# A change to a kernel

A Trainium2 kernel in raw Bass. Each change is traced through the code before it is run; then its result is given, and at the end why.

## The inputs

From the reference program:

~~~python
D_MODEL = 1024
BATCH = 1
SEQ = 256
DEPTH = 2
HEAD_DIM = 64
CHUNK = 64
FOX_HEADS = 4
FOX_BLOCK = 128
GLA_HEADS = 4
GLA_LOWRANK = 16
GLA_TAU = 16.0
RET_HEADS = 4
ROPE_THETA = 10000.0
SSD_HEADS = 8
SSD_GROUPS = 2
SSD_STATE = 64
SSD_CONV = 4
SSD_INNER = SSD_HEADS * HEAD_DIM
SSD_CONV_CH = SSD_INNER + 2 * SSD_GROUPS * SSD_STATE
FOX_W = FOX_HEADS * HEAD_DIM
GLA_W = GLA_HEADS * HEAD_DIM
RET_W = RET_HEADS * HEAD_DIM
N_BRANCH = 4
FFN_HIDDEN = ((8 * D_MODEL + 3 * 256 - 1) // (3 * 256)) * 256
NORM_EPS = 1e-6
IN_SPLITS = (FOX_W, FOX_W, FOX_W, FOX_HEADS,
             GLA_W, GLA_W, GLA_W, GLA_LOWRANK, GLA_W,
             RET_W, RET_W, RET_W, RET_W,
             SSD_INNER, SSD_CONV_CH, SSD_HEADS,
             N_BRANCH * D_MODEL)
N_IN = sum(IN_SPLITS)
N_BRANCHES = 4
BRANCH_WIDTH = D_MODEL // N_BRANCHES
MOBA_HEADS = 4
MOBA_HEAD_DIM = BRANCH_WIDTH // MOBA_HEADS
MOBA_BLOCK = 256
MOBA_TOPK = 3
Q_BLOCK = 128
CONV_WIDTH = 3
DIFF_HEADS = 4
def setup_inputs(seed=0):
    out = dict(first_inputs(seed))
    for name, value in second_inputs(seed + 1).items():
        if name != "x":
            out[name + "_2"] = value
    return out
def setup_inputs(seed=0):
    import zlib
    import numpy as np
    out = dict(_drawn_inputs(seed))
    spreads = {}
    factors = {'fox_qn': 3.825,
     'fox_kn': 5.695,
     'gla_norm': 2.858,
     'ret_norm': 2.851,
     'ssd_conv_b': 3.059,
     'diff_lambda_2': 2.89,
     'ssd_norm': 2.985,
     'diff_subln_g_2': 3.668,
     'pool_scale_2': 2.999,
     'ffn_norm_g_2': 2.861}
    for name, (base, spread) in spreads.items():
        noise = np.random.default_rng([zlib.crc32(name.encode()), seed]).standard_normal(out[name].shape)
        drawn = base * np.exp(spread * noise) if base else spread * noise
        out[name] = jnp.asarray(drawn.astype(out[name].dtype))
    for name, factor in factors.items():
        out[name] = (out[name] * factor).astype(out[name].dtype)
    return out
~~~

## The kernel

This version passes the check below. Parts that the changes do not touch are left out, as marked.

~~~python
import math
from contextlib import ExitStack
import numpy as np
import concourse.bass as bass
from concourse import mybir
F32 = mybir.dt.float32
F32R = mybir.dt.float32r
I32 = mybir.dt.int32
U32 = mybir.dt.uint32
U16 = mybir.dt.uint16
ALU = mybir.AluOpType
ACT = mybir.ActivationFunctionType
AX = mybir.AxisListType.X
P = 128
D = 1024
S = 256
KT = D // P
NT = S // P
# ... lines 19 to 26 left out
FB = 256
RAW = 6
# ... lines 29 to 31 left out
U1 = dict(fq=0, fk=256, fv=512, gq=768, gk=1024, gv=1280, gr=1536, rq=1792, rk=2048, rv=2304, rg=2560, z=2816, xbc=3328)
# ... lines 33 to 56 left out
    at = 0
# ... lines 58 to 62 left out
    return np.eye(P, dtype=np.float32)
# ... lines 64 to 92 left out
                   twice(v["fox_qn"]), twice(v["fox_kn"]), taps(v["ssd_conv_w"]), cols(v["ssd_conv_b"]), none(2)]),
# ... lines 94 to 100 left out
    at, out = 0, []
# ... lines 102 to 125 left out
    J = wa.shape[1] // FB
# ... lines 127 to 144 left out
        for pos, m in enumerate(column_chunks(v["w_in_2"][l], W2RUNS)):
# ... lines 146 to 152 left out
G1 = {
    0: [("narrow", [0])], 1: [("nt", [1]), ("zg", [2])],
# ... lines 155 to 164 stand in the diff
G2 = {
    2: [("aqk", [0, 1])], 3: [(f"as{h}", [h]) for h in range(4)], 5: [(f"at{h}", [h]) for h in range(4)],
    6: [("cx", [0, 1])], 7: [(("yT", 0), [2])], 8: [("pl", [0])], 9: [(("yT", 2), [2])],
# ... lines 168 to 173 stand in the diff
    return i + 1 if k[0] == "mix1" else 1 + sum(p < q for q in Y_AT if Y_AT[q] == i for p in Y_AT)
# ... lines 175 to 178 left out
def program(nc, a, out, stop=99):
    ctx = ExitStack()
    with ctx:
# ... lines 182 to 187 left out
        def sb(name, shape, dtype=F32, at=None):
            size = int(np.prod(shape[1:])) * 4
            if at is None:
                at = top[0]
                top[0] += size + (-size) % 32
                assert top[0] <= base + room, (name, top[0] - base, room)
            return nc.alloc_sbuf_tensor_at(name, shape, dtype, offset=at)
# ... lines 195 to 203 left out
        g_at = top[0]
# ... lines 205 to 210 left out
        gprod = sb("gprod", [P, NT, FB], at=u_at + 6144)
        planes = sb("planes", [P, NT, 2 * FB], U16, at=u_at + 12288)
        planes_t = sb("planes_t", [P, NT, 4, P], U16, at=u_at + 14336)
        gturn = sb("gturn", [P, NT, 2, P], at=u_at + 28672)
# ... lines 215 to 225 left out
        hrow = sb("hrow", [P, NT, D], at=g_at)
        rope_t = sb("rope_t", [P, 3, NT, 8, 32], at=g_at + 8192)
        sq = sb("sq", [P, NT, 512], at=g_at + 16384)
# ... lines 229 to 234 stand in the diff
        ident_t = sb("ident_t", [P, P])
# ... lines 236 to 256 left out
        E = sb("E", [P, 6, 256])
# ... lines 258 to 266 left out
        kq = sb("kq", [P, 4, 2, S], F32R)
        dx = sb("dx", [P, 2, NT, S], at=kq_at + 4096)
        eq_at = top[0]
        eq = sb("eq", [P, 2, 512], F32R)
# ... lines 271 to 294 left out
        ybT = sb("ybT", [P, 2, S], at=u_at + 4 * 2560)
# ... lines 296 to 339 left out
        bank = [ctx.enter_context(nc.psum_tensor(f"bank{i}", [P, 512], F32)) for i in range(8)]
        X = [4, 5, 6, 7]
# ... lines 342 to 348 left out
        free = [sem(f"bank_free{i}") for i in range(8)]
# ... lines 350 to 369 left out
        planes_out, planes_in = sem("planes_out"), [sem(f"planes_in{t}") for t in range(NT)]
        gturn_ready, glo_done = sem("gated_turned"), sem("gated_lo")
# ... lines 372 to 383 left out
        slot_in, xg_in, y_out, rows_back, x_summed = (sem(n) for n in
# ... lines 385 to 391 stand in the diff
                     moba_exp=4, moba_p=4, conv_in=1, dif_exp=8, dif_p=4, kq2_hi=4, y_split=1, d_ss=1, d_rstd=1, y_dif=1, y_conv=1,
                     y_hi_b=4, merged_b=8, whole_b=4, m_hi_b=4)
        T = {name: sem(name) for name in STEPS}
        def at(name, l, n=1):
# ... lines 396 to 401 stand in the diff
        def up_banks(k, n, br):
            if k[0] == "mix1":
# ... lines 404 to 409 left out
        def branch_of(j):
            n, kt = divmod(j, 10)
# ... lines 412 to 431 left out
        for k in phases:
# ... lines 433 to 438 left out
            if k[0] in ("mix1", "mix2"):
                nb, groups, ny = (16, G1, 5) if k[0] == "mix1" else (13, G2, 4)
                for pos in range(2 * nb):
# ... lines 442 to 447 left out
                    if k[0] == "mix2" and pos in UP_AT:
                        br = UP_AT[pos]
                        for n in range(2):
# ... lines 451 to 457 stand in the diff
                            claim((k, "up", n, br), *up_banks(k, n, br), streamed=True)
                    for j in range(4 * ny):
# ... lines 460 to 467 left out
            else:
# ... lines 469 to 489 left out
                else:
                    for j in range(J):
                        for t in range(NT):
                            claim((k, "U", j), 2 * (j % 2) + t, streamed=True)
# ... lines 494 to 499 stand in the diff
# ... lines 500 to 502 left out
        READY = dict(zip(phases, XREADY))
        NEXT = dict(zip(phases, phases[1:]))
        def gated(j):
# ... lines 506 to 511 stand in the diff
            return USE[key, b] + 1
# ... lines 513 to 516 left out
        def yrow(k, kt, part):
            if k[0] == "mix2" and kt > 1:
                return yrows[kt // 2 - 1][part][:, kt % 2, :]
            return (xhi, xlo)[part][:, 8 + kt if kt < 2 else kt - 2, :]
# ... lines 521 to 526 left out
        def walk(eng, J, u0, tr, u1, dn, middle=None, late=lambda: None):
# ... lines 528 to 555 left out
        def job_walk(eng, J, first, last, u0, tr, u1, dn, behind, late, after=lambda j: None):
# ... lines 557 to 594 left out
        def _(sp):
            def fetch_first():
                for i in range(4):
                    w = slice(512 * i, 512 * i + 512)
                    sp.dma_start(raw[:, 0, w], a["wdense"][0][:, w]).then_inc(first_in[i] if i < 3 else raw_full[0], 16)
                sp.dma_start(wsm[:, :, :, :].rearrange("p l k n -> p (l k n)"), a["narrow"]).then_inc(narrow_loaded, 16)
                sp.dma_start(gw2[0:16, :, :], a["gla_w2"].rearrange("l r n -> r l n")).then_inc(narrow_loaded, 16)
            def fetch(c, src, e=0, per=0):
# ... lines 603 to 609 stand in the diff
                if c == 2:
                    sp.dma_start(cst[:, :], a["cst"]).then_inc(cst_loaded, 16)
                if c == 0:
# ... lines 613 to 623 stand in the diff
            def job(e, expert, before):
# ... lines 625 to 628 left out
            sp.wait_ge(routed, 1)
# ... lines 630 to 647 left out
        def _(pe):
# ... lines 649 to 704 left out
            def transposes_to(key, b, srcs):
                pe.wait_ge(free[b], use(key, b))
                for i, src in enumerate(srcs):
                    last = tr(bank[b][:, i * P:(i + 1) * P], src)
                last.then_inc(full[b], 1)
# ... lines 710 to 758 left out
            def attend1(k, pos):
# ... lines 760 to 814 left out
                elif pos in (8, 9):
                    for h in (0, 1) if pos == 8 else (2, 3):
                        pe.wait_ge(T["fox_p"], at("fox_p", l, h + 1))
                        transposes_to((k, f"ft{h}"), X[h], [Pm[:, h, i * P:i * P + P] for i in range(3)])
                elif pos == 10:
                    for h in range(4):
# ... lines 821 to 834 stand in the diff
                        scores(hs, slice(0, P), lambda h, a: kq[strip(h), a, h // 2, 0:P], lambda h, b: kq[strip(h), 2 + b, h // 2, 0:P], True, False)
                        scores(hs, slice(P, 2 * P), lambda h, a: eq[strip(h), a, h // 2 * P:h // 2 * P + P],
                               lambda h, b: eq[strip(h), b, 256 + h // 2 * P:256 + h // 2 * P + P], True, False)
                        scores(hs, slice(2 * P, 3 * P), lambda h, a: kq[strip(h), a, h // 2, P:2 * P],
                               lambda h, b: kq[strip(h), 2 + b, h // 2, P:2 * P], True, True)
                elif pos == 14:
# ... lines 841 to 843 left out
                    values_across((k, "go"), X[0], lambda h: Pm[:, h, :], U1["gv"])
# ... lines 845 to 853 stand in the diff
                    for h in range(4):
                        pe.wait_ge(free[X[h]], ev((k, f"rs{h}"), X[h]))
# ... lines 856 to 863 stand in the diff
                        scores(hs, slice(0, 2 * P), lambda h, a: kq[strip(h), a, h // 2, 0:P], lambda h, b: kq[strip(h), 2 + b, h // 2, :], True, False)
                        scores(hs, slice(2 * P, 3 * P), lambda h, a: kq[strip(h), a, h // 2, P:2 * P],
                               lambda h, b: kq[strip(h), 2 + b, h // 2, P:2 * P], True, True)
# ... lines 867 to 875 stand in the diff
                    scores((2, 3), slice(0, 2 * P), lambda g, a: kq[strip(g), a, 0, 0:P], lambda g, b: kq[strip(g), b, 1, :], True, False)
                    scores((2, 3), slice(2 * P, 3 * P), lambda g, a: kq[strip(g), a, 0, P:2 * P], lambda g, b: kq[strip(g), b, 1, P:2 * P], True, False)
# ... lines 878 to 980 left out
            def mixer(k):
# ... lines 982 to 1012 left out
                def branches():
                    c = c0 + 2 * nb
                    for j in range(4 * ny):
                        n, br, kt = branch_of(j)
# ... lines 1017 to 1020 left out
# ... lines 1021 to 1027 stand in the diff
                            b = bank[banks[t]][:, :]
# ... lines 1029 to 1038 left out
                for pos in range(2 * nb):
# ... lines 1040 to 1060 left out
                    if not first and pos in UP_AT:
# ... lines 1062 to 1070 stand in the diff
                    branches()
                c = c0 + 2 * nb + ny
# ... lines 1073 to 1253 left out
        def _(act):
# ... lines 1255 to 1259 left out
            def go(dst, src, f, **kw):
                return nc.scalar.activation(dst, src, f, **kw)
# ... lines 1262 to 1340 left out
            def evac(key, b, dst, src, f=ACT.Copy, **kw):
                go(dst, src, f, **kw).then_inc(free[b], 1)
            def gemm_out(k, n):
# ... lines 1344 to 1346 left out
                for t in range(NT):
# ... lines 1348 to 1350 left out
                    else:
                        o = (n - mixb) * 512
                        evac((k, "gemm", n), b, gates[:, t, o:o + 512], bank[b][:, :], ACT.Tanh,
                             scale=nstat[:, 6 + t:7 + t])
            def wait_full(key, b):
                act.wait_ge(full[b], fl(key, b))
# ... lines 1357 to 1359 left out
            def conv_gate(l, i):
                if i > 0:
                    act.wait_ge(T["xbc"], at("xbc", l, i))
                act.wait_ge(T["conv_out"], at("conv_out", l, i + 1))
                go(ctanh[:, :, :], E[:, 2 * i:2 * i + 2, :], ACT.Tanh).then_inc(T["conv_tanh"], 1)
            def round_kq(k, key, i, b, scale):
                wait_full((k, key), b)
# ... lines 1367 to 1372 stand in the diff
                    act.wait_ge(rows_out, 16)
# ... lines 1374 to 1392 left out
                    go(strips(0)[:, :, 1:3, :], z[:, :, 260:268].rearrange("p t (r j) -> p t r j", r=2), ACT.Copy).then_inc(T["z_hi"], 1)
# ... lines 1394 to 1409 left out
                elif pos in (8, 9):
                    h = 1 if pos == 8 else 3
# ... lines 1412 to 1432 stand in the diff
                    go(tg[:, :, :], u[:, :, U1["rg"]:U1["rg"] + 256], ACT.Tanh, scale=0.5).then_inc(T["gate_tanh"], 1)
                    for h in (0, 1):
                        go(decay_tile(h), C("rel"), ACT.Exp, scale=LOG_GAMMA[h]).then_inc(T["ret_decay"], 1)
                elif pos == 18:
                    for h in (2, 3):
                        act.wait_ge(free[X[h - 2]], ev((k, f"rs{h - 2}"), X[h - 2]))
                        go(decay_tile(h), C("rel"), ACT.Exp, scale=LOG_GAMMA[h]).then_inc(T["ret_decay"], 1)
                elif pos == 20:
                    act.wait_ge(T["br_ss"], at("br_ss", l, 2))
# ... lines 1442 to 1452 stand in the diff
                elif pos in (24, 27):
# ... lines 1454 to 1496 left out
            def round_y(k, i):
# ... lines 1498 to 1510 stand in the diff
                for i in (2 * half, 2 * half + 1):
                    b = mbank(k, i)
                    wait_full((k, "mT", i), b)
                    go(mhi[:, 2 * i:2 * i + 2, :], bank[b][:, :].rearrange("p (j t) -> p j t", j=2), ACT.Copy,
                       scale=0.5).then_inc(T["m_hi" if k[0] == "mix1" else "m_hi_b"], 1)
            def mixer(k):
                c0, l = CH[k], k[1]
                first = k[0] == "mix1"
                nb, work, ny = (16, work1, 5) if first else (13, work2, 4)
# ... lines 1520 to 1549 left out
            def feed_forward(k, J):
                c0 = CH[k]
                def up_done(j, it, c):
                    conv(c0 + c + 2, it)
                    for t in range(NT):
                        act.wait_ge(w_used, c0 + c + 1 + 6 * it)
                        go(silu[:, t, :], bank[gbank(j, t)][:, 0:FB], ACT.Silu, scale=nstat[:, 4 + t:5 + t]).then_inc(silu_done, 1)
# ... lines 1557 to 1563 stand in the diff
                            act.wait_ge(full[b], fl((k, "T", j), b))
                            src = bank[b][:, 0:FB].rearrange("p (a b) -> p a b", a=2)
                        go(gated(j)[0][:, :, t, :], src, ACT.Copy).then_inc(ghi_done, 1)
                walk(act, J, lambda j, it, c: conv(c0 + c + 2, it) if c else None, turn, up_done, lambda j, it, c: conv(c0 + c + 2, it))
            def gathered(k, e):
                for i in range(2):
                    b = 2 + i
                    act.wait_ge(full[b], fl((k, "gather"), b) + JF[b] * e)
                    go(xhi[:, 4 * i:4 * i + 4, 0:P], bank[b][:, :].rearrange("p (m n) -> p m n", m=4), ACT.Copy).then_inc(gather_hi, 1)
# ... lines 1573 to 1652 left out
        def _(dve):
# ... lines 1654 to 1739 left out
            def wait_full(key, b):
                dve.wait_ge(full[b], fl(key, b))
# ... lines 1742 to 1806 left out
                V.scalar_tensor_tensor(out=xx, in0=ctanh[:, :, :], scalar=1.0, in1=xx, op0=ALU.add, op1=ALU.mult).then_inc(T["xbc"], 1)
            def split_kq(k, key, n, i, b, scale=None):
                dve.wait_ge(T["kq_hi"], at("kq_hi", k[1], n))
                h, src = kq[:, i].rearrange("p a b -> p (a b)").bitcast(F32), bank[b][:, :]
                dst = kq[:, i + 1].rearrange("p a b -> p (a b)")
                if scale is None:
                    V.tensor_tensor(dst, src, h, ALU.subtract).then_inc(free[b], 1)
                else:
                    V.scalar_tensor_tensor(out=dst, in0=src, scalar=scale, in1=h, op0=ALU.mult, op1=ALU.subtract).then_inc(free[b], 1)
# ... lines 1816 to 1823 left out
            def work1(k, pos):
# ... lines 1825 to 1857 left out
                    V.tensor_tensor(q, q, bc(small[:, 0:16].rearrange("p (t h) -> p t h", t=2), HD), ALU.mult).then_inc(T["fox_qn"], 1)
# ... lines 1859 to 1863 left out
                                    strips(0)[:, :, 1:3, :].bitcast(F32), ALU.subtract).then_inc(T["z_lo"], 1)
# ... lines 1865 to 1869 left out
                elif pos in (6, 7):
                    for h in (0, 1) if pos == 6 else (2, 3):
                        maxima((k, f"fs{h}"), X[h], h, Pm[:, h, :], C("mask", P, P), C("mask"))
                    if pos == 6:
# ... lines 1874 to 1879 left out
                            last = V.tensor_tensor(E[:, e, :], E[:, e, :], v, ALU.mult) if o == "gk" else \
                                V.scalar_tensor_tensor(out=E[:, e, :], in0=E[:, e, :], scalar=0.125, in1=v, op0=ALU.mult, op1=ALU.mult)
                        last.then_inc(T["gla_prod"], 1)
                    normalised((0, 1) if pos == 6 else (2, 3), Pm, "fox_exp", "fox_p", l)
                elif pos in (8, 9):
                    h = 0 if pos == 8 else 2
# ... lines 1886 to 1902 stand in the diff
                elif pos == 15:
                    convolved(k, 0)
                    gated_norm(k, (k, "gy"), U1["gq"], U1["gr"], 1, "y_gla")
                elif pos == 18:
                    for h in range(4):
                        b, r = X[h], dec[:, h % 2, :]
                        wait_full((k, f"rs{h}"), b)
# ... lines 1910 to 1912 left out
                elif pos == 20:
                    convolved(k, 2)
                    gated_norm(k, (k, "ry"), U1["rq"], U1["rg"], 2, "y_ret")
                    dve.wait_ge(T["kq_hi"], at("kq_hi", l, 8))
                    V.tensor_tensor(kq[:, 1], E[:, 4:6, :], kq[:, 0].bitcast(F32), ALU.subtract).then_inc(T["cb_lo"], 1)
                elif pos == 22:
                    for g in range(2):
# ... lines 1920 to 1927 stand in the diff
                    hs = range(4) if pos == 24 else range(4, 8)
# ... lines 1929 to 1945 left out
                    V.tensor_tensor(u[:, :, U1["xbc"] + 256 * r:U1["xbc"] + 256 * r + 256], two(bank[b][:, :]), dx[:, r],
                                    ALU.add).then_inc(free[b], 1)
# ... lines 1948 to 2041 left out
            def split_y(k, i):
                l, first = k[1], k[0] == "mix1"
                yc = cols1[:, l, 16:26] if first else cols2[:, l, 17:25]
                name = "y_hi" if first else "y_hi_b"
                if not first and i == 1:
                    dve.wait_ge(T[name], at(name, l, y_turn(k, 1)))
                    for j in range(2):
                        last = V.scalar_tensor_tensor(out=yrow(k, 2 + j, 1), in0=ybT[:, j, :], scalar=yc[:, 2 + j:3 + j],
# ... lines 2050 to 2055 stand in the diff
                first = k[0] == "mix1"
                nb, work, ny = (16, work1, 5) if first else (13, work2, 4)
                mixb = 8 if first else 5
                name, added = ("whole", "merged") if first else ("whole_b", "merged_b")
                def shares(n, br):
                    out_of(k, mixb + 2 * br + n)
                    for t in range(NT):
                        b = up_banks(k, n, br)[t]
                        gg = gates[:, t, br * 1024 + n * 512:br * 1024 + n * 512 + 512]
                        dst = u[:, t, n * 512:n * 512 + 512] if br == 0 else gg
# ... lines 2066 to 2114 left out
                if first:
                    for i in range(1, ny):
                        split_y(k, i)
                    for j in range(4 * ny):
                        if j % 4 == 0:
                            conv(c0 + pos + j // 4 + 2)
                        if branch_end(j):
                            n, br, _ = branch_of(j)
# ... lines 2123 to 2135 left out
            def feed_forward(k, J):
# ... lines 2137 to 2140 left out
                def up_done(j, it, c):
                    conv(c0 + c + 2, it)
                    for t in range(NT):
# ... lines 2144 to 2150 stand in the diff
                    for t in range(NT):
# ... lines 2152 to 2154 left out
                        if j < J - 1:
                            V.tensor_tensor(gl[:, :, t, :], gturn[:, t], gh[:, :, t, :].bitcast(F32), ALU.subtract).then_inc(glo_done, 1)
                        else:
                            V.tensor_tensor(gl[:, :, t, :], bank[b][:, 0:FB].rearrange("p (a b) -> p a b", a=2),
                                            gh[:, :, t, :].bitcast(F32), ALU.subtract).then_inc(free[b], 1)
# ... lines 2160 to 2388 left out
        def _(pool):
            G = nc.gpsimd
# ... lines 2391 to 2395 left out
            def load(dst, src):
                pool.dma_start(dst, src).then_inc(par2_loaded, 16)
            pool.wait_ge(x_loaded, 16 * NT)
            pool.dma_start(onehot[:, :], a["onehot"]).then_inc(bias_loaded, 16)
# ... lines 2400 to 2405 stand in the diff
                if l == 0:
# ... lines 2407 to 2409 left out
                    pool.wait_ge(cst_loaded, 16)
# ... lines 2411 to 2416 stand in the diff
                if l == 0:
                    pool.wait_ge(rot_ready, 1)
                for t in range(NT):
# ... lines 2420 to 2425 left out
                    link(G.tensor_tensor(t2, x1, sn, ALU.mult))
                    link(G.tensor_tensor(x1, t0, t1, ALU.subtract))
# ... lines 2428 to 2442 stand in the diff
                for n, br in ((0, 1), (0, 2), (1, 1), (1, 2)) if first else ((0, 1), (1, 1), (0, 2), (1, 2)):
                    for t in range(NT):
# ... lines 2445 to 2451 left out
                        G.tensor_tensor(m, m, gates[:, t, br * 1024 + n * 512:br * 1024 + n * 512 + 512], ALU.add).then_inc(T[name], 1)
            def turn_blocks(k):
                for j in range(FFJ[k[0]] - 1):
# ... lines 2455 to 2467 stand in the diff
                pool.dma_start(normal_rows.rearrange("(t p) d -> p t d", p=P), hnorm[:, :, :]).then_inc(normal_out, 16)
# ... lines 2469 to 2543 left out
FFJ = {"ffn1": FH1 // FB, "ffn2": FH1 // FB, "moe": FH2 // FB}
# ... lines 2545 to 2564 left out
    arrays.update(cst=constants(), ident=identity(), onehot=bias_buckets(), poolw=pool_matrices(), ones8=np.ones((1, 8), np.float32))
    arrays.update(par=parameter_block(inputs), narrow=narrow_block(inputs))
    for name in _PACKED:
        del arrays[name]
    arrays.update(wdense=dense_stream(inputs), wexpert=expert_stream(inputs))
# ... lines 2570 to 2577 left out
~~~

## The check

Each version is built for the chip and then run in the instruction-level simulator with its race detector on. The run must end, and the outputs must be finite and agree with the reference within bounds. A version can fail by a data race, a semaphore race, a deadlock, NaN or inf, wrong values, a read of memory that it has not written, or a refusal by the build. The simulator fills memory that was never written with NaN and refuses most reads of bytes that still belong to an earlier tile. The race detector takes semaphore waits and drains, with what follows from them, as order. Queue order serves between TensorE's matmuls and transposes, except in the row-tile case below; on another engine it does not order a compute instruction's write after an earlier compute instruction's read, whatever the distance. It also counts as data races, when nothing orders them, two engines on one PSUM bank and 32-partition quadrant, reads included; two matmuls from different row tiles of one tiling mode into one bank and quadrant; and two Pool instructions in which different Q7 cores both read or both write the same 16 partitions, the cores being counted from each operand's start partition. A wait on an engine's compute instruction covers its earlier compute instructions. Most reads of SBUF or PSUM bytes last written under another tensor's name are refused, padding included.

## Change 1, to the kernel above

~~~diff
--- before.py
+++ after.py
@@ -155,10 +155,10 @@
     4: [("fqk", [0, 1]), ("rows", [3])], 5: [("cum", [2, 3])],
     6: [("fs0", [0]), ("fs1", [1])], 7: [("fs2", [2]), ("fs3", [3])],
     8: [("ft0", [0]), ("ft1", [1])], 9: [("ft2", [2]), ("ft3", [3])],
-    10: [(("yT", 0), [0])], 11: [("gt", [1, 2, 3])],
+    10: [(("yT", 0), [0])],
     13: [(f"gs{h}", [h]) for h in range(4)], 14: [("xt0", [2]), ("go", [0])], 15: [("gy", [0])],
-    16: [("rt", [1, 3]), ("xt1", [2])], 18: [(f"rs{h}", [h]) for h in range(4)], 19: [("xt2", [1]), ("ro", [0])], 20: [("ry", [0])],
-    22: [("xs", [0, 1]), ("cb", [2, 3])],
+    16: [("xt1", [2])], 18: [(f"rs{h}", [h]) for h in range(4)], 19: [("xt2", [1]), ("ro", [0])], 20: [("ry", [0])],
+    22: [("cb", [2, 3])],
     24: [(f"sg{h}", [h]) for h in range(4)], 25: [("so0", [0])], 26: [("sy0", [0])],
     27: [(f"sg{h + 4}", [h]) for h in range(4)], 28: [("so1", [0])], 29: [("sy1", [0])],
 }
@@ -168,6 +168,7 @@
     10: [("dqk", [0, 1])], 12: [(f"ds{i}", [i]) for i in range(4)], 14: [("dt0", [0]), ("dt1", [1])], 15: [("do0", [2])], 16: [("dy0", [2])],
     17: [(f"ds{i + 4}", [i]) for i in range(4)], 19: [("dt2", [0]), ("dt3", [1])], 20: [("do1", [2])], 21: [("dy1", [2])], 23: [(("yT", 3), [3])],
 }
+TURNED1 = (("gt", 8, 6), ("rt", 13, 4), ("xs", 17, 4), ("y1", 19, 2), ("y2", 23, 2))
 UP_AT = {14: 0, 18: 1, 22: 2, 24: 3}
 Y_AT = {7: 0, 9: 2, 13: 1, 23: 3}
 def y_turn(k, i):
@@ -229,6 +230,10 @@
         fgain = sb("fgain", [P, D], at=g_at + 16384)
         NC = max(v[0] + v[1] for v in CST.values())
         cst = sb("cst", [P, NC])
+        planes1 = sb("planes1", [P, NT, 2 * FB], U16, at=g_at + 10240)
+        planes1_t = sb("planes1_t", [P, NT, 4, P], U16, at=g_at + 12288)
+        kturn = sb("kturn", [P, 2, 2, S], at=g_at + 4096)
+        eturn = sb("eturn", [P, 2, 2, P], at=g_at + 14336)
         def C(name, lo_=0, n=None):
             at, w = CST[name]
             return cst[:, at + lo_:at + (w if n is None else lo_ + n)]
@@ -385,7 +390,7 @@
             ("slot_in", "gathered_rows_in", "expert_rows_out", "expert_rows_back", "x_summed"))
         moe_gain_in = sem("moe_gain_in")
         dve_link, act_link, pool_link = sem("vector_link"), sem("scalar_link"), sem("pool_link")
-        STEPS = dict(z_abs=1, z_log=1, decay=1, fox_ss=1, fox_rstd=1, fox_qn=1, z_hi=1, z_lo=1, rows_hi=1, kq_hi=8, cb_lo=1, fox_exp=4, fox_p=4,
+        STEPS = dict(z_abs=1, z_log=1, decay=1, fox_ss=1, fox_rstd=1, fox_qn=1, z_hi=1, z_lo=1, rows_hi=1, kq_hi=8, kq_lo=5, y_turned=2, cb_lo=1, fox_exp=4, fox_p=4,
                      gla_prod=1, gla_p=4, gate_tanh=2, br_ss=3, br_rstd=3, y_gla=1, y_ret=1, rope=1, ret_decay=4,
                      conv_out=3, conv_tanh=3, xbc=3, ssd_x=1, ssd_e=8, ssd_p=8, ssd_dx=2, z_tanh=1, y_ssd=1,
                      y_hi=5, merged=8, whole=4, m_hi=4,
@@ -396,6 +401,10 @@
             return l * STEPS[name] + n
         uses, fulls = [0] * 8, [0] * 8
         USE, FULL, CH, FFB, HALF, TURN = {}, {}, {}, {}, {}, {}
+        PLANE, SEND = {}, {}
+        def plane(key, c):
+            PLANE[key] = len(PLANE)
+            SEND.setdefault(c, []).append(key)
         UPS = {}
         def gbank(n, t, k=None):
             return 2 * ((n + (k is not None and k[0] == "mix2")) % 2) + t
@@ -451,7 +460,10 @@
                             claim((k, "up", n, br), *up_banks(k, n, br), streamed=True)
                         UPS[k, br] = len(UPS) + 1
                 if k[0] == "mix1":
-                    for i in range(1, ny):
+                    for name, pos, n in TURNED1:
+                        for i in range(n):
+                            plane((k, name, i), c + pos + i // NT + RAW - 1)
+                    for i in range(3, ny):
                         claim((k, "yT", i), X[i % 4])
                     for n in range(2):
                         for br in range(4):
@@ -494,6 +506,9 @@
                             if j == J - 1:
                                 claim((k, "T", j), 2 * (j % 2) + t)
                     TURN[k] = len(TURN) * NT * (J - 1)
+                    for j in range(J - 1):
+                        for t in range(NT):
+                            plane((k, "g", NT * j + t), c + RAW + (1 if j == 0 else 3 * j))
                     claim((k, "D"), *X, streamed=True)
                     HALF[k, "D"] = len(HALF) + 1
                     c += 3 * J
@@ -506,6 +521,16 @@
             return (ghi2, glo2) if j % 2 else (ghi, glo)
         def turn_no(k, j, t, it=0):
             return TURN[k] + NT * j + t + 1 + 2 * NT * it
+        def plane_no(k, j, t, it=0):
+            return PLANE[k, "g", 0] + NT * j + t + 1 + 2 * NT * it
+        def turned_no(k, name, i):
+            return PLANE[k, name, i] + 1
+        def yturn(i, j):
+            return u[:, j, U1["gk" if i == 1 else "rk"]:U1["gk" if i == 1 else "rk"] + S]
+        def plane_pair(key):
+            n = PLANE[key] % NT
+            a, b = {"mix1": (planes1, planes1_t)}.get(key[0][0], (planes, planes_t))
+            return a[:, n], b[:, n]
         def use(key, b):
             return USE[key, b]
         def ev(key, b):
@@ -603,7 +628,6 @@
                 if c >= RAW:
                     sp.wait_ge(w_used, c - RAW + 1 + per * e)
                 sp.dma_start(raw[:, c % RAW, :], src).then_inc(raw_full[c % RAW], 16)
-            TURNS = {CH[k] + (1 if j == 0 else 3 * j): (k, j) for k in TURN for j in range(FFJ[k[0]] - 1)}
             for t in range(NT):
                 sp.dma_start(x[:, t, :], a["x"][0, t * P:t * P + P, :]).then_inc(x_loaded, 16)
             for c in range(END - 2):
@@ -613,11 +637,10 @@
                     fetch_first()
                 else:
                     fetch(c, a["wdense"][c])
-                    if c - RAW in TURNS:
-                        k, j = TURNS[c - RAW]
-                        for t in range(NT):
-                            sp.wait_ge(planes_out, turn_no(k, j, t))
-                            sp.dma_start_transpose(planes_t[:, t], planes[:, t, :]).then_inc(planes_in[t], 16)
+                    for key in SEND.get(c, ()):
+                        rows, turned = plane_pair(key)
+                        sp.wait_ge(planes_out, PLANE[key] + 1)
+                        sp.dma_start_transpose(turned, rows).then_inc(planes_in[PLANE[key] % NT], 16)
             c0, per = END - 2, 3 * FFJ["moe"]
             def chunk(expert, n):
                 return a["wexpert"][bass.ds(expert, 1), n].rearrange("a p n -> (a p) n")
@@ -821,14 +844,8 @@
                         pe.wait_ge(free[X[h]], ev((k, f"ft{h}"), X[h]))
                     pe.wait_ge(free[X[0]], use((k, "yT", 0), X[0]))
                     values_across((k, "yT", 0), X[0], lambda h: Pm[:, h, :], U1["fv"])
-                elif pos == 11:
-                    pe.wait_ge(T["gla_prod"], at("gla_prod", l))
-                    for i, es in ((1, ((2, 0), (4, 0), (2, 1), (4, 1))), (2, ((0, 0), (0, 1), (5, 0), (5, 1))),
-                                  (3, ((1, 0), (3, 0), (1, 1), (3, 1)))):
-                        transposes_to((k, "gt"), X[i], [E[:, e, p * P:p * P + P] for e, p in es])
                 elif pos == 13:
-                    for i in (1, 2, 3):
-                        pe.wait_ge(free[X[i]], ev((k, "gt"), X[i]))
+                    pe.wait_ge(T["kq_lo"], at("kq_lo", l, 3))
                     for h in range(4):
                         pe.wait_ge(free[X[h]], use((k, f"gs{h}"), X[h]))
                     for hs in ((0, 1), (2, 3)):
@@ -845,9 +862,6 @@
                 elif pos == 15:
                     token_rows((k, "gy"))
                 elif pos == 16:
-                    pe.wait_ge(T["rope"], at("rope", l))
-                    for i, o in ((1, U1["rk"]), (3, U1["rq"])):
-                        transposes_to((k, "rt"), X[i], [u[:, t, o + p * P:o + p * P + P] for p in range(2) for t in range(NT)])
                     conv_columns(k, 1)
                 elif pos == 19:
                     conv_columns(k, 2)
@@ -856,8 +870,7 @@
                     pe.wait_ge(free[X[0]], use((k, "ro"), X[0]))
                     values_across((k, "ro"), X[0], lambda h: Pm[:, h, :], U1["rv"])
                 elif pos == 18:
-                    for i in (1, 3):
-                        pe.wait_ge(free[X[i]], ev((k, "rt"), X[i]))
+                    pe.wait_ge(T["kq_lo"], at("kq_lo", l, 5))
                     for h in range(4):
                         pe.wait_ge(free[X[h]], use((k, f"rs{h}"), X[h]))
                     for hs in ((0, 1), (2, 3)):
@@ -867,9 +880,6 @@
                 elif pos == 20:
                     token_rows((k, "ry"))
                 elif pos == 22:
-                    pe.wait_ge(T["xbc"], at("xbc", l, 3))
-                    for t in range(NT):
-                        transposes_to((k, "xs"), X[t], [E[:, i, t * P:t * P + P] for i in range(4)])
                     pe.wait_ge(T["cb_lo"], at("cb_lo", l))
                     for g in (2, 3):
                         pe.wait_ge(free[X[g]], use((k, "cb"), X[g]))
@@ -1021,7 +1031,9 @@
                         if starts:
                             for b in banks:
                                 pe.wait_ge(free[b], use((k, "up", n, br), b))
-                        if n == 0 and kt % 2 == 0:
+                        if n == 0 and kt in (2, 4):
+                            pe.wait_ge(T["y_turned"], at("y_turned", l, kt // 2))
+                        elif n == 0 and kt % 2 == 0:
                             pe.wait_ge(free[ybank(k, kt // 2)], ev((k, "yT", kt // 2), ybank(k, kt // 2)))
                         for t in range(NT):
                             xh, xl = (yrow(k, kt, part)[:, t * P:t * P + P] for part in range(2))
@@ -1062,9 +1074,7 @@
                         branch_pair(UP_AT[pos])
                 if first:
                     ys = [U1["fq"], U1["gq"], U1["rq"], U1["xbc"], U1["xbc"] + 2 * P]
-                    pe.wait_ge(T["y_gla"], at("y_gla", l))
-                    pe.wait_ge(T["y_ret"], at("y_ret", l))
-                    for i in range(1, ny):
+                    for i in range(3, ny):
                         if i == 3:
                             pe.wait_ge(T["y_ssd"], at("y_ssd", l))
                         turn_y(i, ys[i])
@@ -1367,6 +1377,8 @@
                 go(kq[:, i].rearrange("p a b -> p (a b)"), bank[b][:, :], ACT.Copy, scale=scale).then_inc(T["kq_hi"], 1)
             def work1(k, pos):
                 l = k[1]
+                if pos == 27:
+                    act.wait_ge(gturn_ready, turned_no(k, "y2", 1))
                 if pos % 2 == 1:
                     gemm_out(k, pos // 2)
                 if pos == 16 and l == 0:
@@ -1412,21 +1424,23 @@
                     wait_full((k, f"ft{h}"), X[h])
                     evac(0, X[h], Pm[:, h, :], bank[X[h]][:, 0:384])
                 elif pos == 11:
-                    round_kq(k, "gt", 0, X[1], 1.0)
-                    wait_full((k, "gt"), X[2])
-                    go(eq[:, 0, :], bank[X[2]][:, :], ACT.Copy).then_inc(T["kq_hi"], 1)
-                    round_kq(k, "gt", 2, X[3], 1.0)
+                    act.wait_ge(gturn_ready, turned_no(k, "gt", 1))
+                    go(kq[:, 0], kturn[:, 0], ACT.Copy).then_inc(T["kq_hi"], 1)
+                    act.wait_ge(gturn_ready, turned_no(k, "gt", 3))
+                    go(eq[:, 0, :], eturn[:, :, :, :].rearrange("p e a b -> p (e a b)"), ACT.Copy).then_inc(T["kq_hi"], 1)
+                    act.wait_ge(gturn_ready, turned_no(k, "gt", 5))
+                    go(kq[:, 2], kturn[:, 1], ACT.Copy).then_inc(T["kq_hi"], 1)
                 elif pos == 12:
                     own_gemm(k, 3)
-                    wait_full((k, "gt"), X[2])
-                    wait_full((k, "gt"), X[3])
                     go(tg[:, :, :], u[:, :, U1["gr"]:U1["gr"] + 256], ACT.Tanh, scale=0.5).then_inc(T["gate_tanh"], 1)
                 elif pos == 15:
                     act.wait_ge(T["br_ss"], at("br_ss", l, 1))
                     rsqrt(small[:, 48:56], small[:, 48:56], HD, eps1, T["br_rstd"])
                 elif pos == 16:
-                    round_kq(k, "rt", 0, X[1], 1.0)
-                    round_kq(k, "rt", 2, X[3], 0.125)
+                    act.wait_ge(gturn_ready, turned_no(k, "rt", 1))
+                    go(kq[:, 0], kturn[:, 0], ACT.Copy).then_inc(T["kq_hi"], 1)
+                    act.wait_ge(gturn_ready, turned_no(k, "rt", 3))
+                    go(kq[:, 2], kturn[:, 1], ACT.Copy, scale=0.125).then_inc(T["kq_hi"], 1)
                     conv_gate(l, 1)
                 elif pos == 17:
                     act.wait_ge(T["y_gla"], at("y_gla", l))
@@ -1442,11 +1456,8 @@
                     rsqrt(small[:, 48:56], small[:, 48:56], HD, eps1, T["br_rstd"])
                     act.wait_ge(T["xbc"], at("xbc", l, 3))
                     go(kq[:, 0], E[:, 4:6, :], ACT.Copy).then_inc(T["kq_hi"], 1)
-                elif pos == 22:
-                    for t in range(NT):
-                        wait_full((k, "xs"), X[t])
-                        evac(0, X[t], u[:, t, U1["xbc"]:U1["xbc"] + 512], bank[X[t]][:, :])
                 elif pos == 23:
+                    act.wait_ge(gturn_ready, turned_no(k, "xs", 3))
                     for g in range(2):
                         wait_full((k, "cb"), X[2 + g])
                     go(tgz[:, :, :], u[:, :, U1["z"]:U1["z"] + 512], ACT.Tanh, scale=0.5).then_inc(T["z_tanh"], 1)
@@ -1498,13 +1509,16 @@
                 l, b, first = k[1], ybank(k, i), k[0] == "mix1"
                 ycol = cols1[:, l, 16:26] if first else cols2[:, l, 17:25]
                 straight = not first and i == 1
+                turned = first and i in (1, 2)
                 if straight:
                     act.wait_ge(T["y_conv"], at("y_conv", l))
+                elif turned:
+                    act.wait_ge(gturn_ready, turned_no(k, f"y{i}", 1))
                 else:
                     wait_full((k, "yT", i), b)
                 for j in range(2):
                     kt = 2 * i + j
-                    src = ybT[:, j, :] if straight else bank[b][:, j * 256:j * 256 + 256]
+                    src = ybT[:, j, :] if straight else yturn(i, j) if turned else bank[b][:, j * 256:j * 256 + 256]
                     last = go(yrow(k, kt, 0), src, ACT.Copy, scale=ycol[:, kt:kt + 1])
                 last.then_inc(T["y_hi" if first else "y_hi_b"], 1)
             def round_merged(k, half):
@@ -1557,7 +1571,7 @@
                 def turn(j, it):
                     for t in range(NT):
                         if j < J - 1:
-                            act.wait_ge(gturn_ready, turn_no(k, j, t, it))
+                            act.wait_ge(gturn_ready, plane_no(k, j, t, it))
                             src = gturn[:, t]
                         else:
                             b = gbank(j, t)
@@ -1886,17 +1900,23 @@
                     wait_full((k, f"ft{h}"), X[h])
                     V.tensor_copy(Pm[:, h, :], bank[X[h]][:, 0:384]).then_inc(free[X[h]], 1)
                 elif pos == 11:
-                    split_kq(k, "gt", 3, 0, X[1])
+                    dve.wait_ge(T["kq_hi"], at("kq_hi", l, 3))
+                    V.tensor_tensor(kq[:, 1], kturn[:, 0], kq[:, 0].bitcast(F32), ALU.subtract).then_inc(T["kq_lo"], 1)
                     dve.wait_ge(T["kq_hi"], at("kq_hi", l, 4))
-                    V.tensor_tensor(eq[:, 1, :], bank[X[2]][:, :], eq[:, 0, :].bitcast(F32), ALU.subtract).then_inc(free[X[2]], 1)
-                    split_kq(k, "gt", 5, 2, X[3])
+                    V.tensor_tensor(eq[:, 1, :], eturn[:, :, :, :].rearrange("p e a b -> p (e a b)"), eq[:, 0, :].bitcast(F32),
+                                    ALU.subtract).then_inc(T["kq_lo"], 1)
+                    dve.wait_ge(T["kq_hi"], at("kq_hi", l, 5))
+                    V.tensor_tensor(kq[:, 3], kturn[:, 1], kq[:, 2].bitcast(F32), ALU.subtract).then_inc(T["kq_lo"], 1)
                 elif pos == 13:
                     for h in range(4):
                         clamp_to(Pm[:, h, :], X[h], (k, f"gs{h}"), T["gla_p"])
                 elif pos in (14, 16, 19):
                     if pos == 16:
-                        split_kq(k, "rt", 6, 0, X[1])
-                        split_kq(k, "rt", 7, 2, X[3], 0.125)
+                        dve.wait_ge(T["kq_hi"], at("kq_hi", l, 6))
+                        V.tensor_tensor(kq[:, 1], kturn[:, 0], kq[:, 0].bitcast(F32), ALU.subtract).then_inc(T["kq_lo"], 1)
+                        dve.wait_ge(T["kq_hi"], at("kq_hi", l, 7))
+                        V.scalar_tensor_tensor(out=kq[:, 3], in0=kturn[:, 1], scalar=0.125, in1=kq[:, 2].bitcast(F32), op0=ALU.mult,
+                                               op1=ALU.subtract).then_inc(T["kq_lo"], 1)
                     convolve(k, (14, 16, 19).index(pos))
                 elif pos == 17:
                     convolved(k, 1)
@@ -1920,8 +1940,7 @@
                         wait_full((k, "cb"), X[2 + g])
                         V.tensor_scalar(ccol[:, g, :], bank[X[2 + g]][:, 3 * P:3 * P + 8], -1.0, None, ALU.mult)
                         link(clamp_to(cbm[:, g, :], X[2 + g], (k, "cb")))
-                    for t in range(NT):
-                        dve.wait_ge(free[X[t]], ev((k, "xs"), X[t]))
+                    dve.wait_ge(gturn_ready, turned_no(k, "xs", 3))
                     V.tensor_tensor(heads(u[:, :, 256:768]), heads(u[:, :, U1["xbc"]:U1["xbc"] + 512]), bc(dtv[:, :, :], HD),
                                     ALU.mult).then_inc(T["ssd_x"], 1)
                 elif pos in (24, 27):
@@ -2050,6 +2069,14 @@
                                                       in1=yrow(k, 2 + j, 0).bitcast(F32), op0=ALU.mult, op1=ALU.subtract)
                     last.then_inc(T["y_split"], 1)
                     return
+                if first and i in (1, 2):
+                    dve.wait_ge(T[name], at(name, l, y_turn(k, i)))
+                    for j in range(2):
+                        kt = 2 * i + j
+                        last = V.scalar_tensor_tensor(out=yrow(k, kt, 1), in0=yturn(i, j), scalar=yc[:, kt:kt + 1],
+                                                      in1=yrow(k, kt, 0).bitcast(F32), op0=ALU.mult, op1=ALU.subtract)
+                    last.then_inc(T["y_turned"], 1)
+                    return
                 lo_tiles(ybank(k, i), T[name], at(name, l, y_turn(k, i)), i, lambda kt: yc[:, kt:kt + 1], lambda kt, part: yrow(k, kt, part))
             def mixer(k):
                 c0, l = CH[k], k[1]
@@ -2144,7 +2171,7 @@
                         b = gbank(j, t)
                         dve.wait_ge(silu_done, f0 + 2 * j + t + 1 + 4 * it)
                         if j > 0:
-                            dve.wait_ge(planes_out, turn_no(k, j - 1, t, it))
+                            dve.wait_ge(planes_out, plane_no(k, j - 1, t, it))
                         V.scalar_tensor_tensor(out=gprod[:, t, :], in0=bank[b][:, FB:2 * FB], scalar=nstat[:, 4 + t:5 + t],
                                                in1=silu[:, t, :], op0=ALU.mult, op1=ALU.mult).then_inc(free[b], 1)
                 def turn(j, it):
@@ -2400,6 +2427,15 @@
             pool.dma_start(tab[0:32, :], a["bias_table_2"]).then_inc(bias_loaded, 16)
             pool.dma_start(tab[32:33, :], a["ones8"]).then_inc(bias_loaded, 16)
             pool.dma_start(glab[:, :], a["gla_b"][0].partition_broadcast(P)).then_inc(glab_loaded, 16)
+            def split_halves(key, src):
+                rows, _ = plane_pair(key)
+                G.tensor_copy(rows.rearrange("p (h n) -> p h n", h=2), src.bitcast(U16).rearrange("p (n h) -> p h n", h=2)).then_inc(planes_out, 1)
+            def join_halves(key, dst):
+                _, turned = plane_pair(key)
+                n = PLANE[key]
+                pool.wait_ge(planes_in[n % NT], 16 * (n // NT + 1))
+                G.tensor_copy(dst.bitcast(U16).rearrange("p m (n h) -> p m n h", h=2),
+                              turned.rearrange("p (h m) n -> p m n h", h=2)).then_inc(gturn_ready, 1)
             def mix1(k):
                 l, c0 = k[1], CH[k]
                 G.memset(zs[:, :, :, :].bitcast(F32), 0.0).then_inc(strips_zeroed, 1)
@@ -2411,6 +2447,14 @@
                     for i, name in enumerate(("triu", "ones")):
                         G.tensor_copy(tri[:, i * P:i * P + P], C(name))
                     G.tensor_copy(strip_one[:, 0:3], C("strip")).then_inc(tri_ready, 1)
+                pool.wait_ge(T["gla_prod"], at("gla_prod", l))
+                for i, (dst, tiles) in enumerate((([kturn[:, 0, :, t * P:t * P + P] for t in range(NT)], (2, 4)),
+                                                  ([eturn[:, n] for n in range(2)], (0, 5)),
+                                                  ([kturn[:, 1, :, t * P:t * P + P] for t in range(NT)], (1, 3)))):
+                    for t in range(NT):
+                        split_halves((k, "gt", 2 * i + t), E[:, tiles[t], :])
+                    for t in range(NT):
+                        join_halves((k, "gt", 2 * i + t), dst[t])
                 for n in (3, 4):
                     for t in range(NT):
                         pool.wait_ge(free[gbank(n, t)], ev((k, "gemm", n), gbank(n, t)))
@@ -2428,15 +2472,37 @@
                     link(G.tensor_tensor(t0, x2, cs, ALU.mult))
                     last = G.tensor_tensor(x2, t2, t0, ALU.add)
                 last.then_inc(T["rope"], 1)
+                pool.wait_ge(T["rope"], at("rope", l))
+                pool.wait_ge(T["kq_lo"], at("kq_lo", l, 3))
+                for i, o in enumerate((U1["rk"], U1["rq"])):
+                    for t in range(NT):
+                        split_halves((k, "rt", 2 * i + t), u[:, t, o:o + 256])
+                    for t in range(NT):
+                        join_halves((k, "rt", 2 * i + t), kturn[:, i, :, t * P:t * P + P])
+                for i in (0, 2):
+                    pool.wait_ge(T["xbc"], at("xbc", l, i // 2 + 1))
+                    for t in range(NT):
+                        split_halves((k, "xs", i + t), E[:, i + t, :])
+                    for t in range(NT):
+                        join_halves((k, "xs", i + t), u[:, :, U1["xbc"] + (i + t) * P:U1["xbc"] + (i + t + 1) * P])
+                pool.wait_ge(T["y_gla"], at("y_gla", l))
+                for t in range(NT):
+                    split_halves((k, "y1", t), u[:, t, U1["gq"]:U1["gq"] + 256])
+                for t in range(NT):
+                    join_halves((k, "y1", t), u[:, :, U1["gk"] + t * P:U1["gk"] + t * P + P])
                 pool.wait_ge(T["xbc"], at("xbc", l, 3))
-                for t in range(NT):
-                    pool.wait_ge(free[X[t]], ev((k, "xs"), X[t]))
+                pool.wait_ge(gturn_ready, turned_no(k, "xs", 3))
                 for r in range(2):
                     for t in range(NT):
                         xs = u[:, t, U1["xbc"] + 256 * r:U1["xbc"] + 256 * r + 256].rearrange("p (h d) -> p h d", d=HD)
                         last = G.tensor_tensor(dx[:, r, t, :].rearrange("p (h d) -> p h d", d=HD), xs,
                                                heads8[:, l, 8 + 4 * r:12 + 4 * r].unsqueeze(2).to_broadcast([P, 4, HD]), ALU.mult)
                     last.then_inc(T["ssd_dx"], 1)
+                pool.wait_ge(T["y_ret"], at("y_ret", l))
+                for t in range(NT):
+                    split_halves((k, "y2", t), u[:, t, U1["rq"]:U1["rq"] + 256])
+                for t in range(NT):
+                    join_halves((k, "y2", t), u[:, :, U1["rk"] + t * P:U1["rk"] + t * P + P])
             def merge(k):
                 l, first = k[1], k[0] == "mix1"
                 name = "merged" if first else "merged_b"
@@ -2455,13 +2521,11 @@
                     for t in range(NT):
                         b = gbank(j, t)
                         pool.wait_ge(free[b], ev((k, "U", j), b))
-                        G.tensor_copy(planes[:, t, :].rearrange("p (h n) -> p h n", h=2),
-                                      gprod[:, t, :].bitcast(U16).rearrange("p (n h) -> p h n", h=2)).then_inc(planes_out, 1)
-                    for t in range(NT):
-                        pool.wait_ge(planes_in[t], 16 * (turn_no(k, j, t) - t - 1) // NT + 16)
+                        split_halves((k, "g", NT * j + t), gprod[:, t, :])
+                    for t in range(NT):
                         if TURN[k] + j > 0:
                             pool.wait_ge(glo_done, turn_no(k, j, t) - NT)
-                        G.tensor_copy(gturn[:, t].rearrange("p m n -> p (m n)").bitcast(U16).rearrange("p (m n h) -> p m n h", m=2, h=2), planes_t[:, t].rearrange("p (h m) n -> p m n h", h=2)).then_inc(gturn_ready, 1)
+                        join_halves((k, "g", NT * j + t), gturn[:, t])
             def expert_jobs(k):
                 pool.dma_start(fgain[:, :], a["final_norm_g_2"].partition_broadcast(P)).then_inc(fgain_in, 16)
                 pool.wait_ge(rows_normal, NT)
~~~

### Trace

1. The diff, hunk by hunk.
 - G1 drops bank groups "gt", "rt" and "xs". TURNED1 is added.
 - Buffers are added, all with `at=`: planes1 (g_at+10240, 2048 B), planes1_t (g_at+12288, 2048 B), kturn (g_at+4096, 4096 B), eturn (g_at+14336, 2048 B).
 - STEPS gains kq_lo=5 and y_turned=2.
 - PLANE/SEND number every turn. yT claims start at 3. Feed-forward turns join the same numbering. Helpers plane_no, turned_no, yturn and plane_pair are added.
 - SP sends by SEND instead of TURNS.
 - PE loses the gt, rt, xs and y1/y2 transposes and waits kq_lo and y_turned instead.
 - ACT reads kturn, eturn and yturn after gturn_ready, with a new wait at pos 27.
 - DVE makes low halves from the same buffers. split_y gets a branch for i=1,2.
 - Pool gets split_halves and join_halves, and runs gt, rt, xs, y1 and y2 in mix1.

2. Numbering. Per mix1: gt 0–5, rt 6–9, xs 10–13, y1 14–15, y2 16–17. Pool issues gt, rope, rt, xs, y1, dx, y2: the same order. Every group is even, so slot n%2 equals t. For n=0 the join waits planes_in[0] ≥ 16; for n=6, `16 * (n // NT + 1)` = 64, the fourth transfer on that slot; for n=17, 144 on slot 1. Feed-forward continues at 18, its key `PLANE[k, "g", 0]` being the tuple that plane() stored. One transfer per slot is in flight, since Pool joins n before it splits n+2. That meets the Trainium skill's DMA page on sharing a semaphore between transfers in flight. Counts close.

3. Slot hazards. Split n+2 overwrites planes1 after join n waited for planes_in, so the DMA has read it. The DMA for n+2 overwrites planes1_t after `sp.wait_ge(planes_out, PLANE[key] + 1)`; that increment comes from a Pool instruction after join n, and a wait covers earlier instructions. All the transposes shown are on SP, one stream, as the Trainium skill's DMA page demands.

4. Layout. E[:, 2] split gives 256 low and 256 high u16 columns; the transpose gives four blocks (h m), and the join puts block m, token n at dst[p, m, n]. Old bank X[1] held (2,0),(4,0),(2,1),(4,1): kturn[:, 0, m, t*P:], tiles (2,4), is the same. Old X[2] held (0,0),(0,1),(5,0),(5,1): eturn[:, 0], eturn[:, 1] agree. For xs, channel tile i+t goes to columns xbc+(i+t)*128 for both token tiles, as before. yturn(i, j) is feature block j by 256 tokens. Values agree. The operands are SBUF copies on Pool, with no PSUM.

5. Does planes1 collide with rope_t? rope_t is 3*2*8*32*4 = 6144 bytes, g_at+8192 to 14336. Its parts 1 and 2 are exactly planes1 and planes1_t. Rope follows the gt joins on Pool, and Pool order does not order its write of t2 after the join's read of planes1_t. The printed line `link(G.tensor_tensor(t2, x1, sn, ALU.mult))` comes after left-out rope lines; if the preceding instruction is linked, its wait covers the joins. Those lines are left out. Writes to planes1's bytes need only the DMA done, and the join waited for that. Afterwards `pool.wait_ge(T["rope"], ...)` stands before the rt splits, and DMA writes follow planes_out.

6. Do the gates collide? gates begin, as the wait at 27 suggests, at g_at, with rows of 16384 B. Then n=8 at pos 17 writes 0–2048; n=10 at pos 21 writes 4096–6144 (kturn); n=13 at pos 27 writes 10240–12288 (planes1); n=14 planes1_t; n=15 eturn. The pos 27 wait for y2's last join covers planes1 and planes1_t. For kturn: the DVE read ends with kq_lo 5; PE rs waits kq_lo 5; DVE evacuates rs; ACT at pos 18 waits that free. ACT's own read is inside the same chain through kq_hi. It closes.

7. kq overwritten too early, now that the PE transposes are gone? ACT pos 11 writes kq[:, 0]; fox scores at pos 6, 7 read it. ACT at pos 8 and 9 did wait_full of ft1 and ft3, later on PE. At pos 16 the gs reads (PE pos 13) must be finished: ACT at pos 15 waited br_ss for gy, a product of PE work after gs. dx covers kq[:, 2:4]; Pool writes it after xbc 3, set by DVE at pos 20, after DVE waited full of rs0..3 at pos 18. All close.

8. E overwritten under Pool's reads? DVE convolve at pos 14 writes E[:, 0:2]; at pos 11 DVE waited kq_hi 5, after gturn_ready for gt 5. xs reads E0–1 after xbc 1 and E2–3 after xbc 2; the third convolution touches E4–5. ACT pos 23 waits xs 3 before tgz. DVE at pos 22 writes ccol and cbm before its xs wait; whether they lie over E is in left-out lines.

9. u columns. xs joins write columns xbc+0..255 after xbc 1 and +256..511 after xbc 2; those columns are transposed by conv_columns 0 and 1 before. Pool's dx reads them after `pool.wait_ge(gturn_ready, turned_no(k, "xs", 3))`, a wait on its own write. y1 goes into gk, last read for gla_prod, waited. y2 goes into rk, read by Pool's rt split, which that xs wait covers. Shares write columns 0..1023; gk starts at 1024.

10. round_y for i=1,2 writes xhi[:, 0:4], which the gemm reads through pos 30. ACT formerly waited for PE's yT transposes; now for gturn_ready alone, possibly done at pos 28. Is the last gemm read ordered? If the call stays after the position loop, ACT at pos 31 evacuated gemm 15, whose last `w_used` increment comes after all xhi reads. DVE calls split_y for i≥1 after its loop, and waits y_hi for the low half. The ACT call lines are left out. PE then waits y_turned 1 and 2 at kt 2 and 4; two increments per layer match STEPS.

11. Deadlock through SP. gt 0,1 go after fetch CH+13, gt 4,5 after CH+15. That fetch needs chunk CH+9 used; ACT blocks at pos 11, so PE can do pos 9. rt 2,3 go after CH+19, needing chunk CH+13; ACT blocks at 16. xs 2,3 go after CH+23, needing chunk 17 used and xbc 2 (DVE pos 17). y2 goes after CH+28, needing chunk 22; y_ret comes at pos 20, and ACT blocks at 27. Each split depends on positions whose chunks are already fetched. No cycle.

12. Banks. gs, rs, sg and cb wait by use(), recomputed from G1, so removed groups leave no stale counts. yT 3 and 4 take X[3] and X[0] by claim. kq_hi still makes eight increments per layer; kq_lo makes three at pos 11 and two at 16.

13. Weighing. No fault follows from the printed lines. The riskiest new access is ACT's gate write over planes1 at pos 27, closed by `act.wait_ge(gturn_ready, turned_no(k, "y2", 1))`. The residue is a possible race through left-out aliases (cbm, the rope links, the place of round_y). The forecast is a pass, with a data race as the likeliest alternative.

Verdict before the run: it passes the check (chance of passing: 77 in 100).

### Result

The version failed with a data race.

~~~text
RaceCondition: Single-core race (core 0)
WRITE(rope_t_78) without proper synchronization with prior op READ(planes1_t_83) which is Pool instruction #24, but this WRITE is only synchronized with Pool instructions through #23.
Prior Instruction I-15542 :  PL TensorCopy wait:S[planes_in0]>=48 out=[dt.uint16@kturn_84_set+1024:[[2048, 128], [512, 2], [1, 256]]] in=[dt.uint16@planes1_t_83_set:[[1024, 128], [1, 256], [256, 2]]]  update:S[gated_turned]++1
Current Instruction I-15552 :  PL TensorTensor out=[dt.float32@rope_t_78_set+1024:[[1536, 128], [1, 256]]] in=[dt.float32@u_55_set+1792:[[8192, 128], [64, 8], [1, 32]], dt.float32@rot_95_set:[[128, 128], [0, 8], [1, 32]]] op=AluOpType.mult  update:S[pool_link]++1
~~~

## Trying a fix

Step 5 named it. The read of planes1_t_83 is join gt 4, waiting planes_in0 for 48; the write at rope_t_78+1024 is t2 on those bytes. Nothing waits for join #24 in between. Pool needs a wait on gturn_ready through gt 5 before rope, covering both slots.

~~~diff
--- before.py
+++ after.py
@@ -2456,4 +2456,5 @@
                     for t in range(NT):
                         join_halves((k, "gt", 2 * i + t), dst[t])
+                pool.wait_ge(gturn_ready, turned_no(k, "gt", 5))
                 for n in (3, 4):
                     for t in range(NT):
~~~

The six gt joins already increment gturn_ready, so the wait counts only issued work and changes no total. It orders every later rope write behind both reads of planes1_t. No deadlock follows, since the joins depend on nothing after it. The later rope-to-rt and rt-to-y2 reuses already have waits. The remaining risk is a second fault in left-out lines, such as cbm aliases or the place of round_y; a pass is likelier. Chance of passing: 73 in 100.

The patched version passed the check.

The pass confirms that the added wait closes the reported pair and that it hid no second fault that the check finds; the patched version was not run on a chip. The patch cures the fault under this check's rule. It gives up the overlap of the joins' tails with rope's first products. A wait just before the `t2` line, on gt 4 for t=0 and on gt 5 for t=1, would order less.

## Why change 1 failed

The rule comes from the check: queue order off TensorE does not order a compute instruction's write after an earlier compute instruction's read. The `planes_in` wait of the last gt join covers split 5 before it, but not the join between them. In the earlier passing kernel PE made these transposes, so no Pool join read those bytes before rope.

A chip would likely be unharmed. Both operands cover 128 partitions from 0, and the Trainium skill's GPSIMD page says a core starts the next instruction when it finishes its share, so each core reads its partitions before overwriting them.

The trace in hindsight. Step 5 reached the exact place: Pool's t2 write after "the join's read of planes1_t". It then rested on "if the preceding instruction is linked, its wait covers the joins", and step 13 kept this only as a residue. Step 13 also named ACT's gate write over planes1 as the riskiest new access, while the access that failed was Pool's own rope write over planes1_t.

The printed lines leaned the other way. The first printed `link` stands on t2 itself and the next on `G.tensor_tensor(x1, t0, t1, ALU.subtract)`, so the t0 and t1 products before t2 likely had no link of their own. Their lines are left out, but the message settles the point: t2 was synchronized only through instruction #23, so no wait before it covered join 4. No printed wait on `gturn_ready` by Pool stood between the gt joins and rope, while the same diff adds one, `turned_no(k, "xs", 3)`, before dx.

Listing Pool's printed waits after join 4 would have shown only planes_in for slot 1, the gemm banks and, for l == 0, `rot_ready`; none of them is Pool's own `gturn_ready`. The layout arithmetic and the numbering of steps 2 and 5 hold.

To carry over. When a change lays a new buffer over an old scratch tile used by the same engine, and that engine is not TensorE, find the wait between the last read of the one and the first write of the other. Under this check, a wait or drain that follows from the completion of that read must stand there, most simply a wait on the semaphore that the reading instruction itself increments.
